# A change to a kernel

A Trainium2 kernel in raw Bass. Each change is traced through the code before it is run; then its result is given, and at the end why.

## The inputs

From the reference program:

~~~python
D_MODEL = 1024
BATCH = 1
SEQ = 1024
DEPTH = 1
HEAD_DIM = 64
FOX_HEADS = 8
FOX_WIDTH = FOX_HEADS * HEAD_DIM
MLSTM_HEADS = 8
MLSTM_QK_DIM = 32
MLSTM_V_DIM = 64
MLSTM_QK_WIDTH = MLSTM_HEADS * MLSTM_QK_DIM
MLSTM_V_WIDTH = MLSTM_HEADS * MLSTM_V_DIM
MIX_WIDTH = FOX_WIDTH + MLSTM_V_WIDTH
CONV_WIDTH = 4
FOX_BLOCK = 128
MLSTM_CHUNK = 64
SPLIT_WIDTHS = (FOX_WIDTH, FOX_WIDTH, FOX_WIDTH, FOX_HEADS,
                MLSTM_QK_WIDTH, MLSTM_QK_WIDTH, MLSTM_V_WIDTH,
                MLSTM_HEADS, MLSTM_HEADS, MLSTM_V_WIDTH)
IN_PROJ_WIDTH = sum(SPLIT_WIDTHS)
N_EXPERTS = 32
TOP_K = 4
D_EXPERT = D_MODEL
SWIGLU_ALPHA = 1.702
SWIGLU_LIMIT = 7.0
MOE_BLOCK = 128
NORM_EPS = 1e-5
kernel_name = "hymba_fox_mlstm_moe_layer"
_drawn_inputs = setup_inputs
def setup_inputs(seed: int = 0) -> dict:
    key = jax.random.key(seed)
    ks = jax.random.split(key, 20)
    n = jax.random.normal
    L = DEPTH
    return {
        "x": n(ks[0], (BATCH, SEQ, D_MODEL), jnp.float32),
        "attn_norm_w": 1.0 + 0.02 * n(ks[1], (L, D_MODEL), jnp.float32),
        "w_in": n(ks[2], (L, D_MODEL, IN_PROJ_WIDTH), jnp.float32) * D_MODEL ** -0.5,
        "fox_f_bias": 3.0 + 0.5 * n(ks[3], (L, FOX_HEADS), jnp.float32),
        "fox_q_norm_w": 1.0 + 0.02 * n(ks[4], (L, HEAD_DIM), jnp.float32),
        "fox_k_norm_w": 1.0 + 0.02 * n(ks[5], (L, HEAD_DIM), jnp.float32),
        "fox_out_norm_w": 1.0 + 0.02 * n(ks[6], (L, FOX_WIDTH), jnp.float32),
        "mlstm_conv_w": 0.5 * n(ks[7], (L, CONV_WIDTH, 2 * MLSTM_QK_WIDTH), jnp.float32),
        "mlstm_i_bias": 0.1 * n(ks[8], (L, MLSTM_HEADS), jnp.float32),
        "mlstm_f_bias": 3.0 + 0.5 * n(ks[9], (L, MLSTM_HEADS), jnp.float32),
        "mlstm_out_norm_w": 1.0 + 0.02 * n(ks[10], (L, MLSTM_V_WIDTH), jnp.float32),
        "w_out": n(ks[11], (L, MIX_WIDTH, D_MODEL), jnp.float32) * MIX_WIDTH ** -0.5,
        "moe_norm_w": 1.0 + 0.02 * n(ks[12], (L, D_MODEL), jnp.float32),
        "router_w": n(ks[13], (L, D_MODEL, N_EXPERTS), jnp.float32) * D_MODEL ** -0.5,
        "router_b": 0.01 * n(ks[14], (L, N_EXPERTS), jnp.float32),
        "expert_w_gate_up": n(ks[15], (L, N_EXPERTS, D_MODEL, 2 * D_EXPERT), jnp.float32) * D_MODEL ** -0.5,
        "expert_b_gate_up": 0.01 * n(ks[16], (L, N_EXPERTS, 2 * D_EXPERT), jnp.float32),
        "expert_w_down": n(ks[17], (L, N_EXPERTS, D_EXPERT, D_MODEL), jnp.float32) * D_EXPERT ** -0.5,
        "expert_b_down": 0.01 * n(ks[18], (L, N_EXPERTS, D_MODEL), jnp.float32),
    }
def setup_inputs(seed=0):
    import zlib
    import numpy as np
    out = dict(_drawn_inputs(seed))
    spreads = {}
    factors = {'mlstm_i_bias': 8.0, 'expert_b_gate_up': 8.0, 'expert_b_down': 8.0}
    for name, (base, spread) in spreads.items():
        noise = np.random.default_rng([zlib.crc32(name.encode()), seed]).standard_normal(out[name].shape)
        drawn = base * np.exp(spread * noise) if base else spread * noise
        out[name] = __import__('jax').numpy.asarray(drawn.astype(out[name].dtype))
    for name, factor in factors.items():
        out[name] = (out[name] * factor).astype(out[name].dtype)
    return out
~~~

## The kernel

This version passes the check below. Parts that the changes do not touch are left out, as marked.

~~~python
import math
import concourse.bass as bass
from concourse import mybir
P = 128
D = 1024
S = 1024
TT = S // P
KT = D // P
H = 8
HD = 64
QK = 32
AUG = HD + 2
SC = 2 * HD
VA = HD + 1
NE = 32
TOPK = 4
CH = 512
# ... lines 18 to 23 left out
NW = 3 * UN
# ... lines 25 to 28 left out
HC = CH // 2
C_FQ, C_FK, C_FV, C_FF, C_MQ, C_MV, C_MI, C_MF, C_MO = 0, 512, 1024, 1536, 1544, 2056, 2568, 2576, 2584
def layer_kernel(nc, A, out):
    f32, f32r, i32, u32 = mybir.dt.float32, mybir.dt.float32r, mybir.dt.int32, mybir.dt.uint32
    ALU, ACT, AX = mybir.AluOpType, mybir.ActivationFunctionType, mybir.AxisListType
    X = AX.X
    base = (nc.sbuf_base + 63) // 64 * 64
    KB = 1024
    A_X = base
# ... lines 38 to 40 left out
    class Region:
        def __init__(self, at, size):
            self.at, self.end = at, at + size
        def take(self, name, shape, dt=f32):
            n = 4
            for d in shape[1:]:
                n *= d
            t = nc.alloc_sbuf_tensor_at(name, shape, dt, offset=self.at)
            self.at += (n + 63) // 64 * 64
            assert self.at <= self.end, name
            return t
# ... lines 52 to 66 left out
    ident = ext.take("ident", [P, P])
    A_CONST = ext.at
    ones = ext.take("ones", [P, P])
    before = ext.take("before", [P, P])
# ... lines 71 to 75 left out
    rmsB = ext.take("rmsB", [P, TT])
    A_TR = ext.at
# ... lines 78 to 104 left out
    R = r1c.take("R", [P, S])
# ... lines 106 to 120 left out
    SR = 3
# ... lines 122 to 138 left out
    ps = [bank_pairs[i // 2][:, (i % 2) * CH:(i % 2 + 1) * CH] for i in range(8)]
    def pair(i, n):
        return bank_pairs[i][:, 0:n]
    def dram(name, shape, dt=f32):
        return nc.dram_tensor(name, shape, dt, kind="Internal").ap()
# ... lines 144 to 159 stand in the diff
        return held[-1]
    def run(stage_):
        held.clear()
        stage_()
        nc.clear_and_free_semaphores(list(held))
        nc.all_engine_barrier(sem_only=True)
    def tok(t):
        return slice(t * P, (t + 1) * P)
    def bc(ap, shape):
        return ap.broadcast_to(shape)
# ... lines 170 to 175 left out
        def link(ins):
            n[0] += 1
            ins.then_inc(s, 1)
            eng.wait_ge(s, n[0])
# ... lines 180 to 230 left out
    def stage12():
# ... lines 232 to 234 left out
        s_ss, s_rstd, s_xn, s_tp, s_hi, s_hT = (sem("s1_" + n) for n in ("ss", "rstd", "xn", "tp", "hi", "hT"))
        s_ghi, s_g = sem("s1_ghi"), sem("s1_g")
        s_raw = [sem(f"s1_raw{q}") for q in range(4)]
        s_whi, s_w, s_wused = sem("s1_whi"), sem("s1_w"), sem("s1_wused")
# ... lines 239 to 242 left out
        s_scaled, s_sent = sem("s1_scaled"), [sem(f"s1_sent{i}") for i in range(SR)]
        s_kraw, s_qraw, s_kaug = [sem("s1_kraw0"), sem("s1_kraw1")], sem("s1_qraw"), sem("s1_kaug")
        s_e, s_ln, s_tr, s_R = (sem("s1_" + n) for n in ("e", "ln", "tr", "R"))
# ... lines 246 to 248 left out
        s_qzero, s_qz, s_uz, s_sel, s_init = s2("qzero"), s2("qz"), s2("uz"), s2("sel"), s2("init")
        s_cv, s_sg, s_qk, s_kt, s_ktok = s2("conv"), s2("sig"), s2("qkt"), s2("kt"), s2("ktok")
        s_mb, s_exin, s_ex = s2("mb"), s2("exin"), s2("ex")
# ... lines 252 to 264 left out
        with nc.Block() as block:
# ... lines 266 to 386 left out
            def _(pool):
# ... lines 388 to 441 left out
                def exponents(t):
                    pool.wait_ge(s_mx[t % 2], 16 * (t // 2 + 1))
                    pool.tensor_tensor(MBC[:, t % 2], bc(causalT[:].unsqueeze(1), [P, H, P]), MBC[:, t % 2], ALU.subtract).then_inc(s_Dm, 1)
# ... lines 445 to 615 left out
            def _(dve):
# ... lines 617 to 663 left out
                def state(t):
                    dve.wait_ge(s_upd, t + 1)
                    for h in range(H):
                        j, g = h % 4, h // 4
                        rows, cols = slice(32 * j, 32 * j + 32), slice(j * VA, (j + 1) * VA)
# ... lines 669 to 781 left out
            def _(pe):
                def group(x, between=None):
# ... lines 784 to 790 left out
                    for k in range(KT):
# ... lines 792 to 795 left out
                        if kind == "qk":
                            c, cols = tok(j // 2), slice((j % 2) * CH, (j % 2 + 1) * CH)
# ... lines 798 to 872 left out
                for g in range(2):
# ... lines 874 to 876 left out
                    cols = slice(g * CH, (g + 1) * CH)
# ... lines 878 to 974 left out
    wb4 = r4.take("wb4", [P, D])
    xr = r4.take("xr", [P, 2, D])
    h2T = r4.take("h2T", [P, KT, P])
    r4x = Region(A_X, 52 * KB)
    WRAW = [r4x.take("WRAW0", [P, KT, CH])]
# ... lines 980 to 985 stand in the diff
    expert = ext.take("expert", [P, SSB + 1])
# ... lines 987 to 1001 stand in the diff
    iotaR = r5.take("iotaR", [P, UN])
    iotaU = r5.take("iotaU", [P, NUM])
    tokid = r5.take("tokid", [P, TT])
    srow = r5.take("srow", [P, 1])
    onesR = r5.take("onesR", [P, P], f32r)
    beforeR = r5.take("beforeR", [P, P], f32r)
    selS = r5.take("selS", [P, TT, NE], f32r)
    selF = r5.take("selF", [P, TT, NE])
    posf = r5.take("posf", [P, TT * TOPK])
    posu = r5.take("posu", [P, TT * TOPK])
    posr = r5.take("posr", [P, TT * TOPK])
    nb = r5.take("nb", [P, NE])
    be = r5.take("be", [P, NE])
# ... lines 1015 to 1025 stand in the diff
    braw = Region(A_X + 60 * KB, 4 * KB).take("braw", [P, 2 * CH])
    sel = Region(A_TR, 4 * KB).take("sel", [P, TT * TOPK, NE])
    r5w = Region(A_X + 64 * KB, 10 * KB)
    oneR = r5w.take("oneR", [P, 2, TOPK, UN])
    tokR = r5w.take("tokR", [P, 2, TOPK, UN], f32r)
    oneU = r5w.take("oneU", [P, 2, TOPK, NUM], f32r)
    prod = Region(A_X + 120 * KB, 4 * KB).take("prod", [P, TT * TOPK, NE])
    G = Region(A_CONST + 2 * P * 4, KB).take("G", [P, TT, NE])
# ... lines 1034 to 1036 left out
    b_gu, b_dn = A["expert_b_gate_up"][0], A["expert_b_down"][0]
# ... lines 1038 to 1047 left out
    yb = r6e.take("yb", [P, 2, CH])
    yl = r6e.take("yl", [P, CH])
# ... lines 1050 to 1068 left out
    s_hi, s_w = nc.alloc_semaphore("s6_hi"), nc.alloc_semaphore("s6_w")
    s_sc = nc.alloc_semaphore("s6_rows_back")
    s_ic, s_xg = nc.alloc_semaphore("s6_ic"), [nc.alloc_semaphore(f"s6_xg{h}") for h in range(2)]
    def load_half(sp, c, e, hf):
        for g in range(2):
            ks = slice(hf * HK + 2 * g, hf * HK + 2 * g + 2)
            if c < GU:
                at = (c % 2) * D + (c // 2) * CH
# ... lines 1077 to 1122 left out
    def stage3():
# ... lines 1124 to 1133 left out
        def s4(n):
            return sem("s4_" + n)
        held.extend([*s_wr[0], *s_wr[1]])
        s_wb, s_rw, s_xr, s_st = s4("wb"), s4("rw"), [s4("x0"), s4("x1")], [s4("st0"), s4("st1")]
        s_sh = [s4("sh0"), s4("sh1")]
        s_whi1, s_wlo, s_pr, s_x1, s_ss, s_rs, s_h2, s_rT, s_h2T, s_l, s_lg = (s4(n) for n in ("hi", "w", "product", "x1d", "ss", "rs", "h2", "T", "h2T", "l", "lg"))
# ... lines 1140 to 1148 stand in the diff
        s_ic0 = s5("first_rows")
        def on_sync(sp):
# ... lines 1151 to 1176 left out
            sp.dma_start(wb4[:], A["moe_norm_w"][0].partition_broadcast(P)).then_inc(s_wb, 16)
            sp.dma_start(xr[:, 0], x2[tok(0), :]).then_inc(s_xr[0], 16)
            sp.wait_ge(s_pv, NU)
            sp.wait_ge(s_T, TURN_OF["out", NHEAD - 1] + 1)
# ... lines 1181 to 1186 stand in the diff
                        sp.wait_ge(s_x1, 2 * (t - 1))
                    sp.dma_start(xr[:, t % 2], x2[tok(t), :]).then_inc(s_xr[t % 2], 16)
# ... lines 1189 to 1192 left out
                if t == TT - 1:
                    sp.wait_ge(s_M, TT)
# ... lines 1195 to 1206 stand in the diff
                sp.wait_ge(s_st[i], 16 * HT)
                sp.wait_ge(s_sh[i], 16 * HT)
        def on_gpsimd(pool):
            link = chain(pool, "s3_pool")
            pool.tensor_copy(causR[:], causal[:])
            pool.tensor_copy(identR[:], ident[:]).then_inc(s_const, 1)
# ... lines 1213 to 1259 left out
            pool.iota(srow[:], pattern=[[1, 1]], base=0, channel_multiplier=1, allow_small_or_imprecise_dtypes=True)
            pool.iota(tokid[:], pattern=[[P, TT]], base=-S, channel_multiplier=1, allow_small_or_imprecise_dtypes=True).then_inc(s_it, 1)
            pool.tensor_copy(onesR[:], ones[:])
            pool.tensor_copy(beforeR[:], before[:]).then_inc(s_on, 1)
            pool.memset(absent[:, 0:1], float(S))
# ... lines 1265 to 1291 stand in the diff
            pool.wait_ge(s_ic0, 1)
            gather(pool, 0)
            pool.wait_ge(s_ix, 4)
# ... lines 1295 to 1300 stand in the diff
            def prepared(t, i):
# ... lines 1302 to 1305 left out
                if i < 2:
                    act.activation(KB_[:, 4 * g:4 * g + 4, tok(t)], src, ACT.Copy).then_inc(s_ta, 1)
# ... lines 1308 to 1360 left out
            for q in range(4):
                act.wait_ge(s_wr[1][q], 16)
                act.activation(WH[:, 1, 2 * q:2 * q + 2], WRAW[1][:, 2 * q:2 * q + 2], ACT.Copy).then_inc(s_whi1, 1)
            def turned_out(t, g):
                act.wait_ge(s_rT, 2 * t + g + 1)
                if t >= 1:
                    act.wait_ge(s_l, t)
                act.activation(h2T[:, 4 * g:4 * g + 4].rearrange("p k c -> p (k c)"), ps[4 + g], ACT.Copy).then_inc(s_h2T, 1)
            def squares_of(t):
# ... lines 1370 to 1382 stand in the diff
                    act.activation(btab[:], braw[:], ACT.Copy).then_inc(s_bt, 1)
                if t == TT - 1:
                    for hf in range(2):
                        act.wait_ge(s_raw[0][hf], 32)
                        split_hi(act, 0, hf)
# ... lines 1388 to 1406 stand in the diff
                    act.wait_ge(s_list, t - 1)
                act.activation(tokR[:, t % 2], oneR[:, t % 2], ACT.Copy, scale=tokid[:, t:t + 1]).then_inc(s_tok_r, 1)
            act.wait_ge(s_ixz, 1)
            act.wait_ge(s_list, TT)
            act.activation(idxall[0:UN, :, 0], ps[7][0:UN, 0:SBMAX + 2], ACT.Identity, bias=absent[0:UN, 0:1]).then_inc(s_ix, 1)
# ... lines 1412 to 1417 stand in the diff
                tokens_hi(act, h, h + 1)
        def on_vector(dve):
# ... lines 1420 to 1470 left out
            for u in range(NU):
# ... lines 1472 to 1482 left out
                if q is not None:
                    dve.wait_ge(s_whi, q + 1)
                    dve.tensor_tensor(WL[:, 0, 2 * q:2 * q + 2], WRAW[0][:, 2 * q:2 * q + 2], WH[:, 0, 2 * q:2 * q + 2].bitcast(f32), ALU.subtract).then_inc(s_wlo0, 1)
            def mixed_lo(t):
                dve.wait_ge(s_mhi, t + 1)
                dve.tensor_tensor(XT[:, t % 2, 1].rearrange("p k c -> p (k c)"), pair(1 if t == 0 else 3, D), XT[:, t % 2, 0].bitcast(f32).rearrange("p k c -> p (k c)"), ALU.subtract).then_inc(s_mlo, 1)
            def route(t):
                dve.wait_ge(s_l, t + 1)
                dve.wait_ge(s_rs, t + 1)
# ... lines 1492 to 1497 stand in the diff
                link(dve.tensor_tensor(sel[:, ks], bc(iotaE[:].unsqueeze(1), [P, TOPK, NE]), bc(ixf[:, ks].unsqueeze(2), [P, TOPK, NE]), ALU.is_equal))
                link(dve.tensor_reduce(selF[:, t], sel[:, ks].rearrange("p k e -> p e k"), X, ALU.add))
                dve.tensor_copy(selS[:, t], selF[:, t]).then_inc(s_sel, 1)
            def residual(t, c):
# ... lines 1502 to 1514 stand in the diff
            for q in range(4):
                dve.wait_ge(s_whi1, q + 1)
                ks = slice(2 * q, 2 * q + 2)
                dve.tensor_tensor(WL[:, 1, ks], WRAW[1][:, ks], WH[:, 1, ks].bitcast(f32), ALU.subtract).then_inc(s_wlo, 1)
# ... lines 1519 to 1521 left out
            dve.wait_ge(s_it, 1)
            dve.tensor_tensor(rw[:], rw[:], bc(wbT[:].unsqueeze(2), [P, KT, NE]), ALU.mult).then_inc(s_rww, 1)
            dve.memset(onesE[:], 1.0)
            link(dve.memset(rowkey[:], -1.0))
            for g in range(4):
# ... lines 1527 to 1532 stand in the diff
                residual(t, 1)
                if t == 1:
# ... lines 1535 to 1540 stand in the diff
                    rows = slice(at, at + NE)
                    dve.tensor_tensor(btab[rows], braw[rows], btab[rows].bitcast(f32), ALU.subtract)
                if t >= 1:
                    route(t - 1)
# ... lines 1545 to 1557 stand in the diff
            link(dve.tensor_scalar(nb[:], nb[:], MAGIC, None, ALU.add))
# ... lines 1559 to 1608 left out
        def on_tensor(pe):
# ... lines 1610 to 1730 left out
            def mixed(t):
# ... lines 1732 to 1735 left out
                if t == HT:
# ... lines 1737 to 1739 left out
                for k in range(KT):
# ... lines 1741 to 1748 stand in the diff
                last.then_inc(s_pr, 1)
            def later_tiles(t):
                pe.wait_ge(s_sel, t + 1)
                n = TT - t
                o = ps[6][:, (t + 1) * NE:(TT + 1) * NE].rearrange("p (a e) -> p a e", e=NE)
                pe.matmul(o, onesR[:], bc(selS[:, t:t + 1], [P, n, NE]), start=t == 0, stop=False)
            def turn(t, g):
# ... lines 1756 to 1768 stand in the diff
                    last = pe.matmul(ps[4][:, 0:NE], h2T[:, k], rw[:, k], start=k == 0, stop=k == KT - 1)
# ... lines 1770 to 1773 left out
            for t in range(TT):
# ... lines 1775 to 1783 left out
                project(t, 1)
# ... lines 1785 to 1799 stand in the diff
            pe.matmul(ps[6][:, 0:NE], beforeR[:], selS[:, 0], start=False, stop=False)
# ... lines 1801 to 1806 stand in the diff
                for i in range(2):
                    pe.matmul(ps[5][:, 0:TT * NE], onesR[:], selS[:].rearrange("p t e -> p (t e)"), start=True, stop=True)
                pe.wait_ge(s_tok_r, t + 1)
                pe.wait_ge(s_one_u, t + 1)
                for k in range(TOPK):
                    last = pe.matmul(ps[7][0:UN, 0:NUM], tokR[:, t % 2, k], oneU[:, t % 2, k], start=t == 0 and k == 0, stop=t == TT - 1 and k == TOPK - 1)
                last.then_inc(s_list, 1)
            pe.wait_ge(s_diag, 1)
            pe.matmul(ps[2][:, 0:SSB + 1], ones[:], diag[:], start=True, stop=True).then_inc(s_exp, 1)
            pe.wait_ge(s_tab, 1)
            for j in range(3):
                last = pe.matmul(ps[3][0:1, j * UN:j * UN + SSB + 1], entf[:, j:j + 1], ident[:, 0:SSB + 1], start=True, stop=True)
            last.then_inc(s_tb, 1)
            pe.wait_ge(s_ix, 4)
            for h in range(2):
# ... lines 1822 to 1833 stand in the diff
        s_mm, s_ea, s_up = s6("mm"), s6("evict_act"), s6("up")
# ... lines 1835 to 1840 left out
        held.extend([*s_raw[0], *s_raw[1], *s_raw[2], s_hi, s_w, s_ic, s_sc, *s_xg])
# ... lines 1842 to 1851 stand in the diff
            return slice((c - GU) * UN, (c - GU + 1) * UN), slice((NCH - 1 - c) * UN, (NCH - c) * UN)
        def pick(n):
            return n // 8, n % 8 // 4, n % 4
        def superblocks(eng, narrow, wide):
            eng.wait_ge(s_blocks, 2)
            n = eng.value_load(nblk[0:1, 0:1], min_val=1, max_val=SSB)
            with eng.Fori(0, SSB) as s:
                with eng.If(s < n):
                    two = eng.value_load(tab[0:1, bass.ds(s, 1), 2:3], min_val=0, max_val=1)
                    with eng.If(two > 0):
                        wide(s)
                    with eng.Else():
                        narrow(s)
                with eng.Else():
                    eng.nop()
            return n
        def on_sync(sp):
            def wait(s_, value):
                sp.wait_ge(s_, value)
                sp.sem_inc(s_waited, 1)
# ... lines 1872 to 1875 left out
            def weights(s):
                e, en = begin(s)
                for c in range(NCH):
                    wait(s_w, s * N2 + (2 * (c + 2) + 2))
                    load_half(sp, (c + 5) % NCH, e if c == 0 else en, 1)
                    wait(s_w, s * N2 + (2 * (c + 3) + 1))
                    load_half(sp, c, en, 0)
            sp.wait_ge(s_w, 4)
            load(sp, 4, 0)
# ... lines 1885 to 1894 stand in the diff
        def on_gpsimd(pool):
            def wait(s_, value):
                pool.wait_ge(s_, value)
                pool.sem_inc(s_waited, 1)
# ... lines 1899 to 1915 left out
            def main_rows():
                return bass.IndirectOffsetOnAxis(ap=ycur[:, 0:1], axis=0)
            def left_rows():
                return bass.IndirectOffsetOnAxis(ap=ycur[:, 1:2], axis=0)
            def rows_in(s, both):
                fb = pool.value_load(tab[0:1, bass.ds(s, 1), 1:2], min_val=0, max_val=SBMAX - 1)
                wait(s_sc, s * 32 + 32)
# ... lines 1923 to 1932 stand in the diff
                e = pool.value_load(tab[0:1, bass.ds(s, 1), 0:1], min_val=0, max_val=NE - 1)
                wait(s_pg, s * 64 + 64)
# ... lines 1935 to 1944 stand in the diff
                en = begin(s)
                rows_in(s, False)
                wait(s_bu, s + 1)
# ... lines 1948 to 1950 left out
            def wide(s):
                en = begin(s)
                for i in range(G2):
                    if i == G2 // 2:
                        rows_in(s, True)
                    at = (i % 2) * HC
# ... lines 1957 to 1959 left out
                wait(s_bu, s + 1)
# ... lines 1961 to 1965 left out
            columns(0)
# ... lines 1967 to 1976 stand in the diff
                act.activation(A2[:, 4 * a:4 * a + 4, HI[0]], ps[4 + a].rearrange("p (k c) -> p k c", k=4), ACT.Copy, scale=1.0 / ALPHA).then_inc(s_ahi, 4)
            def block_hi(s, i):
                act.wait_ge(s_a, s * G2 + (2 + i + 1))
                act.activation(A2[:, i, HI_ALL], qa[:, (i % 2) * HC:(i % 2) * HC + NW], ACT.Copy, scale=1.0 / ALPHA).then_inc(s_ahi, 1)
# ... lines 1981 to 1993 left out
            def narrow(s):
# ... lines 1995 to 2019 left out
            def wide(s):
# ... lines 2021 to 2023 left out
                for n in range(GN):
                    a, g, j = pick(n)
                    i, at = 4 * a + j, (n % 2) * NW
# ... lines 2027 to 2040 left out
                for c in range(GU, NCH):
                    act.wait_ge(s_mm, s * N4 + (4 * c + 4))
                    kept, moved = of_left(c)
# ... lines 2044 to 2059 stand in the diff
                dve.scalar_tensor_tensor(out=A2[:, 4 * a:4 * a + 4, LO[0]], in0=ps[4 + a].rearrange("p (k c) -> p k c", k=4), scalar=1.0 / ALPHA,
                                         in1=A2[:, 4 * a:4 * a + 4, HI[0]].bitcast(f32), op0=ALU.mult, op1=ALU.subtract).then_inc(s_act, 4)
# ... lines 2062 to 2083 left out
            def narrow(s):
# ... lines 2085 to 2106 left out
            def wide(s):
                for n in range(GN):
                    a, g, j = pick(n)
                    i, at = 4 * a + j, (n % 2) * NW
# ... lines 2111 to 2141 left out
            dve.sem_inc(s_yl, 2)
# ... lines 2143 to 2161 stand in the diff
                pe.wait_ge(s_x, s * 2 + 2)
                pe.sem_inc(s_waited, 1)
                tokens(pe, h)
            def product(s, o, c, left, ks):
                for k in ks:
                    if k % HK == 0:
                        pe.wait_ge(s_w, s * N2 + (2 * c + 1 + k // HK))
# ... lines 2169 to 2186 left out
            def narrow(s):
                begin(s)
                for c in range(NCH):
# ... lines 2190 to 2196 left out
                    if c < GU:
                        biased = bias_in(o, c)
# ... lines 2199 to 2214 left out
            def wide(s):
# ... lines 2216 to 2239 left out
                for c in range(GU, NCH):
# ... lines 2241 to 2250 left out
                    last.then_inc(s_mm, 2)
# ... lines 2252 to 2269 stand in the diff
        sp_b, pool_b, act_b, dve_b, pe_b = stage6()
# ... lines 2271 to 2311 left out
~~~

## The check

Each version is built for the chip and then run in the instruction-level simulator with its race detector on. The run must end, and the outputs must be finite and agree with the reference within bounds. A version can fail by a data race, a semaphore race, a deadlock, NaN or inf, wrong values, a read of memory that it has not written, or a refusal by the build. The simulator fills memory that was never written with NaN and refuses most reads of bytes that still belong to an earlier tile.

## Change 1, to the kernel above

~~~diff
--- before.py
+++ after.py
@@ -144,16 +144,16 @@
     dQ, dK, dC = dram("dQ", [S, 2 * CH]), dram("dK", [S, 2 * CH]), dram("dC", [2, H, S])
     dV, dMV, dMO = dram("dV", [S, CH]), dram("dMV", [S, CH]), dram("dMO", [S, CH])
     dM = dram("dM", [H, S])
-    dX1, dH2 = dram("dX1", [S, D]), dram("dH2", [S, D])
+    dH2 = dram("dH2", [S, D])
     dG = dram("dG", [S, 2 * NE])
     dNone = dram("dNone", [1, UN])
     dH2half = dH2.rearrange("s (a c) -> (s a) c", a=2)
-    dX1half = dX1.rearrange("s (a c) -> (s a) c", a=2)
     dGhalf = dG.rearrange("s (a e) -> (s a) e", a=2)
     x2 = A["x"].rearrange("b s d -> (b s) d")
     w_in = A["w_in"][0].rearrange("(k p) n -> p k n", p=P)
     w_out = A["w_out"][0].rearrange("(k p) n -> p k n", p=P)
     out2 = out.rearrange("b s d -> (b s) d")
+    out_half = out2.rearrange("s (a c) -> (s a) c", a=2)
     held = []
     def sem(name):
         held.append(nc.alloc_semaphore(name))
@@ -980,6 +980,8 @@
     XT = r4x.take("XT", [P, 2, 2, KT, P], f32r)
     WRAW.append(r4x.take("WRAW1", [P, KT, CH]))
     sqr4 = r4x.take("sqr4", [P, D])
+    XB = 4
+    x1 = Region(A_X + 32 * KB, 16 * KB).take("x1", [P, XB, D])
     idxall = ext.take("idxall", [P, SBMAX + 2, 2], u32)
     tab = ext.take("tab", [1, SSB + 1, 3], i32)
     nblk = ext.take("nblk", [1, 1], i32)
@@ -987,15 +989,20 @@
     rowkey = ext.take("rowkey", [P, 2])
     E1 = ext.at
     r4e = Region(E1, left - (E1 - A_E))
-    x1 = r4e.take("x1", [P, 2, D])
     h2 = r4e.take("h2", [P, 2, D])
+    bdr = Region(r4e.at, 4 * KB).take("bdr", [P, D])
+    yd = r4e.take("yd", [P, D])
+    bd3 = r4e.take("bd3", [P, D], f32r)
     rw = r4e.take("rw", [P, KT, NE])
     rb = r4e.take("rb", [P, NE])
     logits = r4e.take("logits", [P, TT, NE])
     NUM = SBMAX + 4
     r5 = Region(A_X + 52 * KB, 12 * KB)
     m8 = r5.take("m8", [P, TT, 8])
-    g4 = r5.take("g4", [P, TT, TOPK])
+    e4 = r5.take("e4", [P, TOPK])
+    negm = r5.take("negm", [P, TT])
+    zsum = r5.take("zsum", [P, TT])
+    G3 = r5.take("G3", [P, 3, NE], f32r)
     ix8 = r5.take("ix8", [P, TT, 8], u32)
     ixf = r5.take("ixf", [P, TT * TOPK])
     iotaE = r5.take("iotaE", [P, NE])
@@ -1015,11 +1022,11 @@
     bs = r5.take("bs", [P, NE])
     le = r5.take("le", [P, NE])
     ns = r5.take("ns", [P, NE])
+    onesE = r5.take("onesE", [P, NE])
+    entf = r5.take("entf", [P, 4])
+    GT = Region(r5.at, 2 * P * 2).take("GT", [P, P], f32r)
     se = r5.take("se", [P, NE])
     hot = r5.take("hot", [P, NE])
-    onesE = r5.take("onesE", [P, NE])
-    entf = r5.take("entf", [P, 4])
-    gsum = r5.take("gsum", [P, TT])
     diag = r5.take("diag", [P, SSB + 1])
     absent = r5.take("absent", [P, 3])
     rank = r5.take("rank", [P, TT, NE])
@@ -1140,9 +1147,10 @@
         s_M, s_mhi, s_mlo, s_rww = s4("M"), s4("mhi"), s4("mlo"), s4("rww")
         def s5(n):
             return sem("s5_" + n)
-        s_it, s_on, s_sel, s_rank, s_one_r, s_tok_r, s_one_u, s_list, s_e = (s5(n) for n in ("iota", "ones", "sel", "rank", "one_r", "tok_r", "one_u", "list", "exp"))
-        s_m, s_tab, s_tb, s_ix, s_ixz = s5("m"), s5("tabs"), s5("tab_rows"), s5("idx"), s5("idx_zero")
-        s_gates, s_G = s5("gates"), s5("gate_matrix")
+        s_it, s_on, s_sel, s_rank, s_one_r, s_tok_r, s_one_u, s_list = (s5(n) for n in ("iota", "ones", "sel", "rank", "one_r", "tok_r", "one_u", "list"))
+        s_tab, s_tb, s_ix, s_ixz = s5("tabs"), s5("tab_rows"), s5("idx"), s5("idx_zero")
+        s_ex, s_zr, s_G, s_gT, s_gt, s_gb, s_yd, s_xo = (s5(n) for n in ("exponents", "inverse_sums", "gates", "gates_turned", "gates_kept", "down_bias", "bias_out", "x1_biased"))
+        s_bd, s_bhi, s_blo = s5("down_rows"), s5("down_hi"), s5("down_lo")
         s_braw, s_diag, s_exp, s_bt, s_bT, s_btT = s5("braw"), s5("diag"), s5("expert"), s5("btable"), s5("bturned"), s5("btT")
         HT = TT // 2
         s_wlo0 = s4("w0")
@@ -1181,6 +1189,11 @@
             sp.dma_start(rw[:], A["router_w"][0].rearrange("(k p) e -> p k e", p=P)).then_inc(s_rw, 16)
             sp.dma_start(wbT[:], A["moe_norm_w"][0].rearrange("(k p) -> p k", p=P), allow_slow_non_contiguous=True).then_inc(s_rw, 16)
             sp.dma_start(rb[:], A["router_b"][0].partition_broadcast(P)).then_inc(s_rw, 16)
+            for g in range(3):
+                sp.dma_start(bdr[NE * g:NE * g + NE], b_dn).then_inc(s_bd, 16)
+            def finished(u):
+                sp.wait_ge(s_xo, u + 1)
+                sp.dma_start(out2[tok(u), :], x1[:, u % XB]).then_inc(s_st[u % 2], 16)
             for t in range(TT + 1):
                 if 1 <= t < TT:
                     if t >= 2:
@@ -1195,12 +1208,14 @@
                     load(sp, 0, 0)
                     load(sp, 1, 0)
                 if t >= 1:
-                    sp.wait_ge(s_x1, 2 * t)
-                    sp.dma_start(dX1[tok(t - 1), :], x1[:, (t - 1) % 2]).then_inc(s_st[(t - 1) % 2], 16)
                     sp.wait_ge(s_h2, t)
                     sp.dma_start(dH2[tok(t - 1), :], h2[:, (t - 1) % 2]).then_inc(s_sh[(t - 1) % 2], 16)
+                if t >= 3:
+                    finished(t - 3)
             sp.wait_ge(s_l, TT)
             load(sp, 2, 0)
+            finished(TT - 2)
+            finished(TT - 1)
             sp.wait_ge(s_w, 2)
             load(sp, 3, 0)
             for i in range(2):
@@ -1265,27 +1280,43 @@
             pool.memset(absent[:, 1:2], float(2 * S))
             pool.memset(absent[:, 2:3], float(2 * S + 1)).then_inc(s_ixz, 1)
             pool.wait_ge(s_wb, 16)
+            def gates(u):
+                pool.wait_ge(s_sel, u + 1)
+                pool.wait_ge(s_zr, u + 1)
+                link(pool.tensor_scalar(G[:, u], G[:, u], zsum[:, u:u + 1], None, ALU.mult))
+                link(pool.tensor_tensor(G[:, u], G[:, u], selF[:, u], ALU.mult))
+                if u >= 1:
+                    pool.wait_ge(s_gT, u)
+                link(pool.tensor_copy(G3[:, 0], G[:, u]))
+                pool.tensor_copy(G3[:, 2], G[:, u])
+                pool.tensor_tensor(G3[:, 1], G[:, u], G3[:, 0].bitcast(f32), ALU.subtract).then_inc(s_G, 1)
+            def biased(u):
+                pool.wait_ge(s_yd, 2 * u + 2)
+                pool.wait_ge(s_rT, 2 * u + 2)
+                if u == TT - 1:
+                    pool.wait_ge(s_h2, TT)
+                pool.tensor_tensor(x1[:, u % XB], x1[:, u % XB], yd[:], ALU.add).then_inc(s_xo, 1)
             for t in range(TT):
                 pool.wait_ge(s_ss, t + 1)
                 r = rmsB[:, t:t + 1]
                 link(inv_root(pool, link, r, r, D))
                 pool.sem_inc(s_rs, 1)
                 if t == TT - 1:
+                    gates(t - 1)
+                    biased(t - 2)
                     continue
                 if t >= 2:
                     pool.wait_ge(s_sh[t % 2], 16 * (t // 2))
-                link(pool.tensor_scalar(h2[:, t % 2], x1[:, t % 2], r, None, ALU.mult))
+                link(pool.tensor_scalar(h2[:, t % 2], x1[:, t % XB], r, None, ALU.mult))
                 pool.tensor_tensor(h2[:, t % 2], h2[:, t % 2], wb4[:], ALU.mult).then_inc(s_h2, 1)
-            pool.wait_ge(s_sel, TT)
-            pool.tensor_tensor(g4[:], m8[:, :, 0:TOPK], bc(m8[:, :, 0:1], [P, TT, TOPK]), ALU.subtract).then_inc(s_m, 1)
-            pool.tensor_tensor(G[:], logits[:], bc(m8[:, :, 0:1], [P, TT, NE]), ALU.subtract).then_inc(s_m, 1)
-            pool.wait_ge(s_e, 2)
-            link(pool.tensor_tensor(G[:], G[:], selF[:], ALU.mult))
-            pool.wait_ge(s_gates, 1)
-            pool.tensor_tensor(G[:], G[:], bc(gsum[:].unsqueeze(2), [P, TT, NE]), ALU.mult).then_inc(s_G, 1)
-            pool.wait_ge(s_G, 1)
+                if t >= 1:
+                    gates(t - 1)
+                if t >= 2:
+                    biased(t - 2)
+            gates(TT - 1)
+            biased(TT - 2)
+            biased(TT - 1)
             for i in range(2):
-                pool.wait_ge(s_st[i], 16 * HT)
                 pool.wait_ge(s_sh[i], 16 * HT)
             pool.wait_ge(s_ix, 2)
             pool.tensor_copy(icur[:, 0:1], idxall[:, 0, 0:1]).then_inc(s_ic0, 1)
@@ -1295,6 +1326,8 @@
             pool.tensor_copy(icur[:, 1:2], idxall[:, 0, 1:2]).then_inc(s_ic, 1)
             pool.wait_ge(s_ic, 1)
             gather(pool, 1)
+            for i in range(2):
+                pool.wait_ge(s_st[i], 16 * HT)
             for j in range(2):
                 pool.dma_start(dG[:, j * NE:(j + 1) * NE].rearrange("(t p) e -> p t e", p=P), G[:]).then_inc(s_sc, 16)
         def on_scalar(act):
@@ -1370,13 +1403,36 @@
                 act.wait_ge(s_x1, 2 * t + 2)
                 if t >= 1:
                     act.wait_ge(s_ss, t)
-                act.activation(sqr4[:], x1[:, t % 2], ACT.Square, accum_out=rmsB[:, t:t + 1]).then_inc(s_ss, 1)
+                act.activation(sqr4[:], x1[:, t % XB], ACT.Square, accum_out=rmsB[:, t:t + 1]).then_inc(s_ss, 1)
+            def exponents(u):
+                act.wait_ge(s_sel, u + 1)
+                act.activation(e4[:], m8[:, u, 0:TOPK], ACT.Exp, bias=negm[:, u:u + 1], accum_out=zsum[:, u:u + 1])
+                act.activation(G[:, u], logits[:, u], ACT.Exp, bias=negm[:, u:u + 1]).then_inc(s_ex, 1)
+            def gates_kept(u):
+                act.wait_ge(s_gT, u + 1)
+                act.activation(GT[0:3 * NE], ps[4][0:3 * NE, P:2 * P], ACT.Copy).then_inc(s_gt, 1)
+            def bias_out(u, c, bank):
+                act.wait_ge(s_gb, 2 * u + c + 1)
+                if c == 0 and u >= 1:
+                    act.wait_ge(s_xo, u)
+                act.activation(yd[:, c * CH:(c + 1) * CH], bank, ACT.Copy).then_inc(s_yd, 1)
             for t in range(TT):
+                if t >= 3:
+                    bias_out(t - 3, 0, ps[5])
+                if t >= 2:
+                    exponents(t - 2)
+                if t >= 3:
+                    bias_out(t - 3, 1, ps[5])
                 if t + 1 < TT:
                     mixed_hi(t + 1)
                 if t >= 1:
                     turned_out(t - 1, 0)
                     turned_out(t - 1, 1)
+                if t >= 2:
+                    gates_kept(t - 2)
+                if t == 1:
+                    act.wait_ge(s_bd, 48)
+                    act.activation(bd3[0:3 * NE], bdr[0:3 * NE], ACT.Copy).then_inc(s_bhi, 1)
                 if t == 2:
                     act.wait_ge(s_bt, 1)
                     act.wait_ge(s_mix, NHEAD)
@@ -1388,19 +1444,25 @@
                     turned_out(t, 0)
                 squares_of(t)
             turned_out(TT - 1, 1)
+            for c in range(2):
+                bias_out(TT - 3, c, ps[c])
+            exponents(TT - 2)
+            gates_kept(TT - 2)
             def split_first(c, hf):
                 act.wait_ge(s_raw[c][hf], 32)
                 split_hi(act, c, hf)
             act.wait_ge(s_pr, 2 * TT)
             split_first(1, 0)
             act.wait_ge(s_bT, 1)
-            act.wait_ge(s_m, 1)
-            act.activation(g4[:], g4[:], ACT.Exp).then_inc(s_e, 1)
-            act.wait_ge(s_m, 2)
+            exponents(TT - 1)
             for q in range(2):
                 act.activation(btT[:, :, 4 * q:4 * q + 4], ps[q][:, 0:8 * NE].rearrange("p (g i e) -> p g i e", g=2, i=4), ACT.Copy).then_inc(s_btT, 1)
-            act.activation(G[:], G[:], ACT.Exp).then_inc(s_e, 1)
+            for c in range(2):
+                bias_out(TT - 2, c, ps[2 + c])
+            gates_kept(TT - 1)
             split_first(1, 1)
+            for c in range(2):
+                bias_out(TT - 1, c, ps[c])
             for t in range(TT):
                 act.wait_ge(s_one_r, t + 1)
                 if t >= 2:
@@ -1412,6 +1474,8 @@
             act.activation(idxall[UN:P, :, 0], ps[7][0:UN, 1:SBMAX + 3], ACT.Identity, bias=absent[0:UN, 0:1]).then_inc(s_ix, 1)
             act.activation(idxall[0:UN, :, 1], ps[7][0:UN, 2:SBMAX + 4], ACT.Identity, scale=2.0, bias=absent[0:UN, 1:2]).then_inc(s_ix, 1)
             act.activation(idxall[UN:P, :, 1], ps[7][0:UN, 2:SBMAX + 4], ACT.Identity, scale=2.0, bias=absent[0:UN, 2:3]).then_inc(s_ix, 1)
+            for i in range(2):
+                act.wait_ge(s_st[i], 16 * HT)
             split_first(2, 0)
             split_first(2, 1)
             for h in range(2):
@@ -1492,6 +1556,7 @@
                 dve.scalar_tensor_tensor(out=logits[:, t], in0=ps[4][:, 0:NE], scalar=rmsB[:, t:t + 1], in1=rb[:], op0=ALU.mult, op1=ALU.add).then_inc(s_lg, 1)
                 dve.wait_ge(s_lg, t + 1)
                 link(dve.max(m8[:, t], logits[:, t]))
+                dve.tensor_scalar(negm[:, t:t + 1], m8[:, t, 0:1], -1.0, None, ALU.mult)
                 link(dve.max_index(ix8[:, t], m8[:, t], logits[:, t]))
                 ks = slice(t * TOPK, (t + 1) * TOPK)
                 link(dve.tensor_copy(ixf[:, ks], ix8[:, t, 0:TOPK]))
@@ -1502,13 +1567,13 @@
                 dve.wait_ge(s_pr, 2 * t + c + 1)
                 if c == 0:
                     dve.wait_ge(s_xr[t % 2], 16 * (t // 2 + 1))
-                if c == 0 and t >= 2:
-                    dve.wait_ge(s_st[t % 2], 16 * (t // 2))
-                    dve.wait_ge(s_ss, t - 1)
-                    dve.wait_ge(s_h2, t - 1)
-                    dve.wait_ge(s_rT, 2 * (t - 1))
+                if c == 0 and t >= XB:
+                    dve.wait_ge(s_st[t % 2], 16 * ((t - XB) // 2 + 1))
                 cols = slice(c * CH, (c + 1) * CH)
-                dve.tensor_tensor(x1[:, t % 2, cols], xr[:, t % 2, cols], ps[2 * (t % 2) + c], ALU.add).then_inc(s_x1, 1)
+                dve.tensor_tensor(x1[:, t % XB, cols], xr[:, t % 2, cols], ps[2 * (t % 2) + c], ALU.add).then_inc(s_x1, 1)
+            def inverse(u):
+                dve.wait_ge(s_ex, u + 1)
+                dve.reciprocal(zsum[:, u:u + 1], zsum[:, u:u + 1]).then_inc(s_zr, 1)
             outputs(NHEAD - 1)
             mixed_lo(0)
             sums(NHEAD - 1)
@@ -1527,6 +1592,8 @@
                 keyed = dve.tensor_scalar(rowkey[32 * g:32 * g + NE, g // 2:g // 2 + 1], srow[32 * g:32 * g + NE], -32.0 * g, None, ALU.add)
             link(keyed)
             for t in range(TT):
+                if t >= 2:
+                    inverse(t - 2)
                 residual(t, 0)
                 if t + 1 < TT:
                     mixed_lo(t + 1)
@@ -1535,6 +1602,10 @@
                     dve.wait_ge(s_braw, 16 * 8)
                     up = braw[:, CH:2 * CH]
                     dve.tensor_scalar(up, up, 1.0, None, ALU.add).then_inc(s_bt, 1)
+                if t == 2:
+                    dve.wait_ge(s_bhi, 1)
+                    low = slice(2 * NE, 3 * NE)
+                    dve.tensor_tensor(bd3[low], bdr[low], bd3[low].bitcast(f32), ALU.subtract).then_inc(s_blo, 1)
                 if t in (3, 4):
                     dve.wait_ge(s_bt, 2)
                     at = 32 if t == 3 else 96
@@ -1545,13 +1616,11 @@
             last = TT - 1
             dve.wait_ge(s_rs, TT)
             dve.wait_ge(s_sh[last % 2], 16 * (last // 2))
-            dve.scalar_tensor_tensor(out=h2[:, last % 2], in0=x1[:, last % 2], scalar=rmsB[:, last:last + 1], in1=wb4[:],
+            dve.scalar_tensor_tensor(out=h2[:, last % 2], in0=x1[:, last % XB], scalar=rmsB[:, last:last + 1], in1=wb4[:],
                                      op0=ALU.mult, op1=ALU.mult).then_inc(s_h2, 1)
+            inverse(TT - 2)
             route(last)
-            dve.wait_ge(s_e, 1)
-            link(dve.tensor_reduce(gsum[:], g4[:], X, ALU.add))
-            link(dve.reciprocal(gsum[:], gsum[:]))
-            dve.tensor_tensor(g4[:], g4[:], bc(gsum[:].unsqueeze(2), [P, TT, TOPK]), ALU.mult).then_inc(s_gates, 1)
+            inverse(TT - 1)
             dve.wait_ge(s_rank, 1)
             totals = ps[6][:, TT * NE:(TT + 1) * NE]
             link(dve.tensor_scalar(nb[:], totals, 1.0 / UN, (UN - 1.0) / (2 * UN), ALU.mult, ALU.add))
@@ -1741,8 +1810,25 @@
                     src = MIX[:, t, k * P:(k + 1) * P] if k < 4 else MY[:, t, (k - 4) * P:(k - 3) * P]
                     last = pe.transpose((ps[2 + k // 4] if t == 0 else ps[6 + k // 4])[:, (k % 4) * P:(k % 4 + 1) * P], src, ident[:])
                 last.then_inc(s_M, 1)
+            def gates_turned(u):
+                pe.wait_ge(s_G, u + 1)
+                pe.transpose(ps[4][0:3 * NE, P:2 * P], G3[:].bitcast(f32).rearrange("p j e -> p (j e)"), ident[:]).then_inc(s_gT, 1)
+            def down_bias(u, c, bank):
+                if c == 0:
+                    pe.wait_ge(s_gt, u + 1)
+                if u == 0 and c == 0:
+                    pe.wait_ge(s_blo, 1)
+                pe.matmul(bank, GT[0:3 * NE], bd3[0:3 * NE, c * CH:(c + 1) * CH], start=True, stop=True).then_inc(s_gb, 1)
             def project(t, c):
                 for k in range(KT):
+                    if c == 0 and t >= 3 and k == 2:
+                        down_bias(t - 3, 0, ps[5])
+                    if c == 0 and t >= 3 and k == 6:
+                        pe.wait_ge(s_yd, 2 * (t - 3) + 1)
+                        down_bias(t - 3, 1, ps[5])
+                    if c == 1 and t >= 2 and k == 4:
+                        pe.wait_ge(s_h2T, 2 * (t - 1) + 1)
+                        gates_turned(t - 2)
                     if t == 0 and c == 1 and k % 2 == 0:
                         pe.wait_ge(s_wlo, k // 2 + 1)
                     last = mm3(pe, ps[2 * (t % 2) + c], XT[:, t % 2, 0, k], XT[:, t % 2, 1, k], WH[:, c, k], WL[:, c, k], k == 0, k == KT - 1)
@@ -1756,13 +1842,19 @@
                 pe.wait_ge(s_x1, 2 * t + g + 1)
                 if t >= 1 and g == 0:
                     pe.wait_ge(s_lg, t)
+                if t >= 2 and g == 0:
+                    pe.wait_ge(s_gt, t - 1)
+                if t >= 2 and g == 1 and t < TT - 1:
+                    pe.wait_ge(s_yd, 2 * (t - 1))
                 for i in range(4):
                     k = 4 * g + i
-                    last = pe.transpose(ps[4 + g][:, i * P:(i + 1) * P], x1[:, t % 2, k * P:(k + 1) * P], ident[:])
+                    last = pe.transpose(ps[4 + g][:, i * P:(i + 1) * P], x1[:, t % XB, k * P:(k + 1) * P], ident[:])
                 last.then_inc(s_rT, 1)
             def router(t):
                 if t == 0:
                     pe.wait_ge(s_rww, 1)
+                if t >= 1:
+                    pe.wait_ge(s_gt, t)
                 for k in range(KT):
                     if k % 4 == 0:
                         pe.wait_ge(s_h2T, 2 * t + k // 4 + 1)
@@ -1785,15 +1877,22 @@
                 if t >= 1:
                     router(t - 1)
             turn(TT - 1, 0)
+            for c in range(2):
+                down_bias(TT - 3, c, ps[c])
             turn(TT - 1, 1)
+            pe.wait_ge(s_h2T, 2 * (TT - 1) + 1)
+            gates_turned(TT - 2)
             router(TT - 1)
             pe.wait_ge(s_bt, 1)
+            pe.wait_ge(s_yd, 2 * (TT - 2))
             for g in range(2):
                 for i in range(2 * GU):
                     a, j = i // 4, i % 4
                     rows, at = slice(64 * a, 64 * a + NE), g * CH + j * P
                     last = pe.transpose(ps[a][:, (4 * g + i % 4) * NE:(4 * g + i % 4 + 1) * NE], braw[rows, at:at + P], ident[rows, rows])
             last.then_inc(s_bT, 1)
+            for c in range(2):
+                down_bias(TT - 2, c, ps[2 + c])
             pe.wait_ge(s_on, 1)
             for t in range(TT - 1):
                 later_tiles(t)
@@ -1801,6 +1900,10 @@
             pe.matmul(ps[6][:, NE:(TT - 1) * NE], beforeR[:], selS[:, 1:TT - 1].rearrange("p t e -> p (t e)"), start=False, stop=False)
             later_tiles(TT - 1)
             pe.matmul(ps[6][:, (TT - 1) * NE:TT * NE], beforeR[:], selS[:, TT - 1], start=False, stop=True).then_inc(s_rank, 1)
+            gates_turned(TT - 1)
+            pe.wait_ge(s_btT, 2)
+            for c in range(2):
+                down_bias(TT - 1, c, ps[c])
             for i in range(16):
                 pe.matmul(ps[5][:, 0:TT * NE], onesR[:], selS[:].rearrange("p t e -> p (t e)"), start=True, stop=True)
             for t in range(TT):
@@ -1822,12 +1925,6 @@
                 pe.wait_ge(s_xg[h], 16)
                 tokens(pe, h)
         return on_sync, on_gpsimd, on_scalar, on_vector, on_tensor
-    r7 = Region(A_X, 128 * KB)
-    acc = r7.take("acc", [P, TT, D])
-    G3 = r7.take("G3", [P, TT, 3 * NE], f32r)
-    GT = r7.take("GT", [P, S], f32r)
-    bdr = r7.take("bdr", [P, D])
-    bd3 = r7.take("bd3", [P, D], f32r)
     def stage6():
         def s6(n):
             return sem("s6_" + n)
@@ -1842,10 +1939,6 @@
         s_yl, s_ev, s_fo, s_half = s6("left_rows"), s6("rows_out"), s6("folded"), s6("left_half")
         s_yc, s_pg, s_gc = s6("rows_now"), s6("rows_in"), s6("gates_now")
         G2, N2, GN, N4 = 2 * GU, 2 * NCH, 4 * GU, 4 * NCH
-        def s7(n):
-            return sem("s7_" + n)
-        s_x1, s_sent = [s7(f"x{t}") for t in range(TT)], s7("out")
-        s_bd, s_bhi, s_blo, s_g3, s_gT, s_gt, s_yb, s_xb = s7("bias"), s7("bias_hi"), s7("bias_lo"), s7("gates3"), s7("gates_turned"), s7("gates_kept"), s7("y_bias"), s7("x_bias")
         G1 = 2 * G2
         HI_ALL, LEFT = slice(0, NW), slice(P, 2 * P)
         def of_left(c):
@@ -1885,10 +1978,7 @@
             sp.wait_ge(s_w, 5)
             load_half(sp, 5, 0, 0)
             n = superblocks(sp, weights, weights)
-            for t in range(TT):
-                sp.wait_ge(s_xb, t + 1)
-                sp.dma_start(out2[tok(t), :], acc[:, t]).then_inc(s_sent, 16)
-            sp.wait_ge(s_sent, 16 * TT)
+            wait(s_sc, n * 32 + 32)
             for i in range(3):
                 for hf in range(2):
                     wait(s_raw[i][hf], n * 64 + (64 if i < 2 or hf == 0 else 32))
@@ -1923,10 +2013,10 @@
                 pool.tensor_copy(ycur[:], idxall[:, bass.ds(fb, 1)].rearrange("p u a -> p (u a)")).then_inc(s_yc, 1)
                 wait(s_yc, s + 1)
                 pool.indirect_dma_start(gx[:, 0:2].rearrange("p j e -> p (j e)"), None, dG, main_rows(), bounds_check=S - 1, oob_is_err=False).then_inc(s_pg, 16)
-                pool.indirect_dma_start(yb[:].rearrange("p j c -> p (j c)"), None, dX1, main_rows(), bounds_check=S - 1, oob_is_err=False).then_inc(s_pg, 16)
+                pool.indirect_dma_start(yb[:].rearrange("p j c -> p (j c)"), None, out2, main_rows(), bounds_check=S - 1, oob_is_err=False).then_inc(s_pg, 16)
                 pool.indirect_dma_start(gx[:, 2], None, dGhalf, left_rows(), bounds_check=2 * S - 1, oob_is_err=False).then_inc(s_pg, 16)
                 if both:
-                    pool.indirect_dma_start(yl[:], None, dX1half, left_rows(), bounds_check=2 * S - 1, oob_is_err=False).then_inc(s_pg, 16)
+                    pool.indirect_dma_start(yl[:], None, out_half, left_rows(), bounds_check=2 * S - 1, oob_is_err=False).then_inc(s_pg, 16)
                 else:
                     pool.dma_start(none[:], dG[0:1, 0:NE]).then_inc(s_pg, 16)
             def gates_in(s):
@@ -1935,10 +2025,10 @@
                 pool.tensor_copy(gcur[:], gx[:, :, bass.ds(e, 1)].rearrange("p j a -> p (j a)")).then_inc(s_gc, 1)
             def rows_back(s, both):
                 wait(s_ev, s * 2 + 4)
-                pool.indirect_dma_start(dX1, main_rows(), yb[:].rearrange("p j c -> p (j c)"), None, bounds_check=S - 1, oob_is_err=False).then_inc(s_sc, 16)
+                pool.indirect_dma_start(out2, main_rows(), yb[:].rearrange("p j c -> p (j c)"), None, bounds_check=S - 1, oob_is_err=False).then_inc(s_sc, 16)
                 if both:
                     wait(s_yl, s * 2 + 4)
-                    pool.indirect_dma_start(dX1half, left_rows(), yl[:], None, bounds_check=2 * S - 1, oob_is_err=False).then_inc(s_sc, 16)
+                    pool.indirect_dma_start(out_half, left_rows(), yl[:], None, bounds_check=2 * S - 1, oob_is_err=False).then_inc(s_sc, 16)
                 else:
                     pool.dma_start(dNone[:, 0:NE], none[:]).then_inc(s_sc, 16)
             def narrow(s):
@@ -1967,10 +2057,6 @@
             n = superblocks(pool, narrow, wide)
             wait(s_xg[0], n * 16 + 16)
             wait(s_xg[1], n * 16 + 16)
-            wait(s_hi, n * N2 + 6)
-            wait(s_w, n * N2 + 5)
-            for g in range(3):
-                pool.dma_start(bdr[NE * g:NE * g + NE], b_dn).then_inc(s_bd, 16)
         def on_scalar(act):
             def act_hi(s, a):
                 act.wait_ge(s_aT, s * G2 + (a + 1) * 4)
@@ -2044,16 +2130,7 @@
                     act.activation(lo2[kept], ps[2 * (c % 2) + 1][moved], ACT.Copy).then_inc(s_fo, 1)
                     round_next(s, c)
             act.activation(warm[:], onec[:], ACT.Silu).then_inc(s_warm, 1)
-            n = superblocks(act, narrow, wide)
-            act.wait_ge(s_hi, n * N2 + 6)
-            act.wait_ge(s_w, n * N2 + 5)
-            act.wait_ge(s_sc, n * 32 + 32)
-            for t in range(TT):
-                act.dma_start(acc[:, t], dX1[tok(t), :]).then_inc(s_x1[t], 16)
-            act.wait_ge(s_bd, 48)
-            act.activation(bd3[0:3 * NE], bdr[0:3 * NE], ACT.Copy).then_inc(s_bhi, 1)
-            act.wait_ge(s_gT, 1)
-            act.activation(GT[0:3 * NE], pair(3, S)[0:3 * NE], ACT.Copy).then_inc(s_gt, 1)
+            superblocks(act, narrow, wide)
         def on_vector(dve):
             def act_lo(s, a):
                 dve.wait_ge(s_ahi, s * G2 + (a + 1) * 4)
@@ -2143,19 +2220,7 @@
             split_lo(dve, 1, 0, 3)
             split_lo(dve, 1, 1, 4)
             split_lo(dve, 2, 0, 5)
-            n = superblocks(dve, narrow, wide)
-            dve.wait_ge(s_w, n * N2 + 5)
-            dve.tensor_copy(G3[:, :, 0:NE], G[:]).then_inc(s_g3, 1)
-            dve.wait_ge(s_g3, 1)
-            dve.tensor_copy(G3[:, :, 2 * NE:3 * NE], G3[:, :, 0:NE].bitcast(f32)).then_inc(s_g3, 1)
-            dve.tensor_tensor(G3[:, :, NE:2 * NE], G[:], G3[:, :, 0:NE].bitcast(f32), ALU.subtract).then_inc(s_g3, 1)
-            dve.wait_ge(s_bhi, 1)
-            low = slice(2 * NE, 3 * NE)
-            dve.tensor_tensor(bd3[low], bdr[low], bd3[low].bitcast(f32), ALU.subtract).then_inc(s_blo, 1)
-            for t in range(TT):
-                dve.wait_ge(s_x1[t], 16)
-                dve.wait_ge(s_yb, t + 1)
-                dve.tensor_tensor(acc[:, t], acc[:, t], pair(t % 3, D), ALU.add).then_inc(s_xb, 1)
+            superblocks(dve, narrow, wide)
         def on_tensor(pe):
             def next_tokens(h, s):
                 pe.wait_ge(s_xg[h], s * 16 + 32)
@@ -2252,18 +2317,6 @@
                     o = ps[2 * (c % 2) + 1]
                     left_product(o, c, range(KT)).then_inc(s_mm, 2)
             superblocks(pe, narrow, wide)
-            pe.wait_ge(s_g3, 3)
-            for t in range(TT):
-                last = pe.transpose(pair(3, S)[0:3 * NE, tok(t)], G3[:, t].bitcast(f32), ident[:])
-            last.then_inc(s_gT, 1)
-            pe.wait_ge(s_gt, 1)
-            pe.wait_ge(s_blo, 1)
-            for t in range(TT):
-                if t >= 3:
-                    pe.wait_ge(s_xb, t - 2)
-                for j in range(2):
-                    last = pe.matmul(ps[2 * (t % 3) + j], GT[0:3 * NE, tok(t)], bd3[0:3 * NE, j * CH:(j + 1) * CH], start=True, stop=True)
-                last.then_inc(s_yb, 1)
         return on_sync, on_gpsimd, on_scalar, on_vector, on_tensor
     def stage36():
         sp_a, pool_a, act_a, dve_a, pe_a = stage3()
~~~

### Trace

**Step 1, inventory in diff order.**
- DRAM: `dX1` and `dX1half` go; `out_half` views `out2`.
- SBUF: `x1` gets four slots at A_X+32 KB; `bdr` and `yd` share 4 KB; `bd3` follows. In r5, `g4` and `gsum` give way to `e4`, `negm`, `zsum`, `G3`; `GT` overlays what follows `entf`.
- Semaphores: `s_ex, s_zr, s_G, s_gT, s_gt, s_gb, s_yd, s_xo, s_bd, s_bhi, s_blo`.
- Sync: `bdr` loads, `finished(u)`. Pool: `gates(u)`, `biased(u)`, moved `s_st` waits.
- Scalar: `exponents`, `gates_kept`, `bias_out`, `bd3`. Vector: `negm`, `inverse`, changed `residual` waits.
- Tensor: `gates_turned` in bank 4; `down_bias` in bank 5, then banks 0 to 3.
- Stage 6: rows go through `out2`; the old tail is removed; sync waits `s_sc`.

**Step 2, x1 placement.** WRAW0 takes 0–16 KB, XT 16–32, WRAW1 32–48, so `x1` lies exactly on WRAW1. Can tile 0 land before WRAW1 is read? Scalar's reads end with `s_whi1` 4. Vector waits `s_whi1, q + 1` for every q, does its own four WL reads, and only then enters the loop with `residual(0, 0)`. Before that loop Vector passes `link(dve.memset(rowkey[:], -1.0))` and `link(keyed)`, waits on its own increments issued after those reads, so that overlay is ordered. Which stage 6 buffers share 32–48 KB is left out. Scalar has gained `s_st[i], 16 * HT` before `split_first(2, 0)`, but the addresses cannot be confirmed.

**Step 3, bdr, yd, bd3.** r4e loses 8 KB of x1 and gains 4+4, so `rw` keeps its address. `bdr` is loaded before `yd` is used. Last bdr read: Vector at t=2, incrementing `s_blo`. First yd write: `bias_out(0,0)`, after `s_gb` 1, whose matmul waits `s_blo, 1`. That closes it. The early DMA comes after `s_pv, NU` and `s_T`, like the rw load; earlier tenants of those bytes are not printed.

**Step 4, r5 bytes.** Can growth reach `braw`, at r5+8 KB? m8 256, e4/negm/zsum 192, G3 384, ix8 256, ixf and iotaE 256: 1344. With UN=64 (partition slices of idxall suggest it) and NUM near 100: iotaR 256, iotaU 448, tokid and srow 128, onesR and beforeR 1024, selS and selF 2048, pos tensors 384, nb to ns 640, onesE 128, entf 64: 6464. Overlay part 512, absent 64, rank 1024: 8064, under 8192. The constants are partly unseen, but the fit is close and sufficient on this estimate.

**Step 5, GT overlay.** GT is 512 bytes over se 128, hot 128 and diag (256 if SSB+1 is 49 to 64). `absent`, memset early by Pool, then starts just after. The last GT reader is `down_bias(7)`, which PE issues after the `s_rank` increment. Vector may proceed after `s_rank, 1`. Does it write se or hot before that read? Lines 1559 to 1608 are left out. If se follows the list loop, whose PE matmuls come after `down_bias(7)`, it is ordered; otherwise it races. This remains open.

**Step 6, bank 4.** PE at t=5: `turn(4,0)` waits `s_lg` 4 and `s_gt` 3; h2T copied, `s_h2T` 9; `gates_turned(3)` writes columns 128–255; `router(4)` waits `s_gt` 4, given by `gates_kept(3)`. Each writer follows the previous reader. At the end, `gates_turned(6)` waits `s_h2T` 15 and router(7) waits `s_gt` 7. `gates_turned(7)` waits `s_G` 8, behind `s_sel` 8 and hence behind the Vector logits read.

**Step 7, bank 5.** At t=3, `down_bias(0,0)` overwrites the bank that turned_out(1,1) read; router(1) had waited `s_h2T` 4. Its second half waits `s_yd` 1. `turn(2,1)` waits `s_yd` 2. At t=7 the same gives `turn(6,1)` waiting `s_yd` 10, both halves of tile 4. `turn(7,1)` omits the wait, but nothing writes bank 5 between. Clean.

**Step 8, late banks.** `down_bias(5)` uses banks 0/1 after turn(7,0) waited `s_x1` 15, so residual(6) has read them. The braw transposes wait `s_yd` 12. `down_bias(6)` uses 2/3 after `s_x1` 16. `down_bias(7)` waits `s_btT` 2. The diag and tab matmuls into 2/3 come after `s_tok_r`, which Scalar gives after every `bias_out`.

**Step 9, cycle at a middle trip.** t=5: Scalar `bias_out(2,0)` needs project(5,0) k=2, which needs `s_gt` 3 from Scalar trip 4. PE k=6 needs `s_yd` 5, just produced. `exponents(3)` needs route(3), from Vector trip 4. Vector `inverse(3)` opens trip 5, then Pool trip 4 runs gates(3), PE k=4 of project(5,1) turns them, and Scalar `gates_kept(3)` proceeds. `squares_of(5)` comes afterwards and nothing above needs it. No cycle.

**Step 10, the ends.** t=0 skips the new helpers by their guards; at t=1 only Pool's `gates(0)` runs. Last: Scalar bias_out(5), exponents(6); Vector inverse(6) follows the last h2, whose `s_rs` 8 precedes Pool's gates(6). PE gates_turned(6), router(7), route(7). Scalar then waits `s_bT`; PE gives it after `s_yd` 12. exponents(7), inverse(7), gates(7), gates_turned(7), gates_kept(7), down_bias(7), bias_out(7), biased(7), finished(7). `split_first(1,1)` needs load 1, issued long before. `load(sp, 2, 0)` precedes both finishes. The chain ends.

**Step 11, x1 reuse and s_st.** residual(4,0) waits `s_st[0]` 16, tile 0; t=7 waits `s_st[1]` 32, tile 3. Could tile 2's store supply part of the 16? It needs `s_xo` 3, after Pool trip 4's `s_ss` 5, hence after residual(4). Not ambiguous. Readers of a slot: Pool passed `s_ss`, read it for h2 under `link`, which waits for that read, and waits `s_rT, 2 * u + 2`; tile 7 also waits `s_h2` 8. The in-place add is thus safe.

**Step 12, e4, GT, G3, yd reuse.** exponents(u) waits route(u), after Vector's inverse(u-1) saw `s_ex` u. gates_kept(u+1) follows gates_turned(u+1), issued after down_bias(u,1). G3 waits `s_gT, u`; yd waits `s_xo, u`.

**Step 13, arithmetic.** G3 is hi, lo, hi; bd3 is hi, hi, lo: hi·hi + lo·hi + hi·lo. zsum sums exp of the top four and is inverted before use; G is masked by selF. The bias enters x1 only after h2 and the turns have read it. Pool's operands are SBUF; Scalar evacuates PSUM. K=96 and N=512 are legal for one bank.

**Step 14, output and tail.** Pool waits both `s_st` at 64 before dG, so gathers from `out2` follow the stores. dG's G is final because the last multiply is linked. `s_sc` starts at 32 and gains 32 per superblock; sync waits n*32+32. The removed `s_hi` waits leave one trailing split; sync still reaches `s_w` n*12+5, and the block end covers compute queues as far as printed.

**Step 15, weighing.** No printed line gives a fault. The riskiest new access is GT over se, hot and diag, whose closing lines are unseen; next is x1 under stage 6 preloads. The closest printed reuse, the in-place `biased` add, is closed by `pool.wait_ge(s_rT, 2 * u + 2)`. If anything fails, a data race is the likeliest; the forecast is a pass.

Verdict before the run: it passes the check (chance of passing: 77 in 100).

### Result

The version passed the check. It also gave the right result on a Trainium2 chip.

## Why change 1 passed

A near version failed with a data race:

~~~text
PsumBankConflict: PSUM bank conflict (core 0): Activation READ(banks4_5) and the earlier PE WRITE(banks4_5) both use PSUM bank 4, partitions 0-31, and nothing orders them: the earlier instruction is PE instruction #2350 and engine Activation is only synchronized with PE instructions through #2334.
Prior Instruction I-8395 :  PE Matmult out=[dt.float32@banks4_5_set:[[1024, 128], [1, 32]]] in=[dt.float32@rw_149_set+96:[[256, 128], [1, 32]], dt.float32@h2T_134_set+384:[[1024, 128], [1, 128]]] start_tensor_calc=False stop_tensor_calc=False tile_size=(128, 128) tile_position=(0, 0) 
[cut]
~~~

From that version to this one:

~~~diff
--- before.py
+++ after.py
@@ -1854,4 +1854,6 @@
                 if t == 0:
                     pe.wait_ge(s_rww, 1)
+                if t >= 1:
+                    pe.wait_ge(s_gt, t)
                 for k in range(KT):
                     if k % 4 == 0:
~~~

The change puts a second tenant in PSUM bank 4: `gates_turned(u)` writes columns 128–255, read by Scalar's `gates_kept(u)`, while `router(t)` writes columns 0–31. Different columns do not help: the PSUM page of the Trainium skill says two engines on one bank and 32-partition quadrant at once collide.

PE issues `gates_turned(t - 1)` and then `router(t)`. Scalar reads the transpose only after `s_gT`, and nothing else makes PE wait for that read: `s_h2T` comes from `turned_out(t, ...)`, which stands before `gates_kept(t - 1)` in Scalar's queue. The line that closes this is `pe.wait_ge(s_gt, t)` in `router`, because `gates_kept(t - 1)` raises `s_gt` to t.

The near version differs only by lacking that line and its guard. Its message names an Activation read of `banks4_5` against a PE matmul into 32 columns from `rw` and `h2T` at +384, which is `router` at k = 3, in bank 4, partitions 0–31. The read is most likely `gates_kept`, since the message does not print the Activation instruction. The rule comes from both the message and the skill page. This version passed the simulator and gave the right result on a chip; the near version's chip behaviour is not run.

The trace in hindsight. Step 6 decided it: it follows bank 4 from transpose to copy to `router(4)`, which "waits `s_gt` 4, given by `gates_kept(3)`", and at the end `router(7)` with `s_gt` 7. These are the waits the near version lacks. Step 15 ranked the GT overlay as the riskiest access instead.

Step 5 left GT against se and hot open because the Vector lines are left out; steps 2 and 3 rest on unseen stage 6 addresses and earlier tenants. Step 4 guesses UN and NUM, and step 14 takes 12 for N2, whose NCH is not printed. The pass settles the doubts about the overlays, early loads and fit for the checker, without showing the closing lines.

To carry over. When a change puts a second result into a PSUM bank at other columns, check that each later PE write to that bank and quadrant waits for the other engine's last read of either result.
